# A change to a kernel

A Trainium2 kernel in raw Bass. Each change is traced through the code before it is run; then its result is given, and at the end why.

## The inputs

From the reference program:

~~~python
D_MODEL = 1024
BATCH = 1
SEQ = 128
DEPTH = 2
DEC_BATCH = 1
DEC_SEQ = 512
PAST_LEN = 256
GRID_W = 64
N_MIXERS = 2
N_GLA_LAYERS = (DEPTH + 1) // 2
N_DIFF_LAYERS = DEPTH // 2
GLA_HEADS = 4
GLA_DK = D_MODEL // 2 // GLA_HEADS
GLA_DV = D_MODEL // GLA_HEADS
GLA_HK = GLA_HEADS * GLA_DK
GLA_HV = GLA_HEADS * GLA_DV
GLA_RANK = 16
GLA_TAU = 16.0
GLA_CHUNK = 64
DIFF_HEADS = 8
DIFF_DH = D_MODEL // DIFF_HEADS // 2
DIFF_DV = 2 * DIFF_DH
ROPE_THETA = 10000.0
Q_BLOCK = 128
D_FF = (((8 * D_MODEL + 2) // 3 + 255) // 256) * 256
EPS = 1e-6
kernel_name = 'hybrid_gla_diffattn_diffusion_step'
_drawn_inputs = setup_inputs
def setup_inputs(seed: int = 0) -> dict:
    key = jax.random.key(seed)
    ks = iter(jax.random.split(key, 40))
    f32 = jnp.float32
    def nrm(shape, scale):
        return jax.random.normal(next(ks), shape, f32) * scale
    D = D_MODEL
    NG, ND = N_GLA_LAYERS, N_DIFF_LAYERS
    return {
        'x_prompt': nrm((BATCH, SEQ, D), 1.0),
        'x_sample': nrm((DEC_BATCH, DEC_SEQ, D), 1.0),
        'state_gla_fwd': nrm((DEC_BATCH, NG, GLA_HEADS, GLA_DK, GLA_DV), 1.0),
        'state_gla_bwd': nrm((DEC_BATCH, NG, GLA_HEADS, GLA_DK, GLA_DV), 1.0),
        'cache_diff_k': nrm((DEC_BATCH, ND, PAST_LEN, DIFF_HEADS, 2, DIFF_DH), 1.0),
        'cache_diff_v': nrm((DEC_BATCH, ND, PAST_LEN, DIFF_HEADS, DIFF_DV), 1.0),
        'c': nrm((DEC_BATCH, D), 1.0),
        'c_ctx': nrm((D,), 1.0),
        'w_ada': nrm((DEPTH, D, 6 * D), 0.5 * D ** -0.5),
        'b_ada': nrm((DEPTH, 6 * D), 0.01),
        'g_mix_norm': 1.0 + nrm((DEPTH, D), 0.02),
        'g_ffn_norm': 1.0 + nrm((DEPTH, D), 0.02),
        'w_gla_in': nrm((NG, D, 2 * GLA_HK + 2 * GLA_HV), D ** -0.5),
        'w_gla_g1': nrm((NG, 2, D, GLA_RANK), D ** -0.5),
        'w_gla_g2': nrm((NG, 2, GLA_RANK, GLA_HK), GLA_RANK ** -0.5),
        'b_gla_g': nrm((NG, 2, GLA_HK), 0.1),
        'g_gla_head': 1.0 + nrm((NG, GLA_DV), 0.02),
        'w_gla_out': nrm((NG, GLA_HV, D), GLA_HV ** -0.5),
        'w_diff_qkv': nrm((ND, D, 3 * D), D ** -0.5),
        'lam_q': nrm((ND, 2, DIFF_DH), 0.1),
        'lam_k': nrm((ND, 2, DIFF_DH), 0.1),
        'g_diff_head': 1.0 + nrm((ND, DIFF_DV), 0.02),
        'w_diff_out': nrm((ND, DIFF_HEADS * DIFF_DV, D), (DIFF_HEADS * DIFF_DV) ** -0.5),
        'w_ffn_gate': nrm((DEPTH, D, D_FF), D ** -0.5),
        'w_ffn_up': nrm((DEPTH, D, D_FF), D ** -0.5),
        'w_ffn_down': nrm((DEPTH, D_FF, D), D_FF ** -0.5),
        'g_final': 1.0 + nrm((D,), 0.02),
    }
def setup_inputs(seed=0):
    import zlib
    import numpy as np
    out = dict(_drawn_inputs(seed))
    spreads = {}
    factors = {'state_gla_fwd': 8.0,
     'state_gla_bwd': 8.0,
     'g_ffn_norm': 7.358,
     'g_gla_head': 8.0,
     'lam_k': 7.208,
     'g_diff_head': 64.0,
     'g_final': 7.78,
     'cache_diff_k': 3.278}
    for name, (base, spread) in spreads.items():
        noise = np.random.default_rng([zlib.crc32(name.encode()), seed]).standard_normal(out[name].shape)
        drawn = base * np.exp(spread * noise) if base else spread * noise
        out[name] = __import__('jax').numpy.asarray(drawn.astype(out[name].dtype))
    for name, factor in factors.items():
        out[name] = (out[name] * factor).astype(out[name].dtype)
    return out
~~~

## The kernel

This version passes the check below. Parts that the changes do not touch are left out, as marked.

~~~python
import math
from contextlib import ExitStack
import concourse.bass as bass
from concourse import mybir
F32 = mybir.dt.float32
F32R = mybir.dt.float32r
ALU = mybir.AluOpType
ACT = mybir.ActivationFunctionType
AX_X = mybir.AxisListType.X
P = 128
D = 1024
KD = D // P
# ... lines 13 to 18 left out
DEPTH = 2
GH, DK, DV = 4, 128, 256
RANK, TAU = 16, 16.0
CH = 64
NCH = T // CH
SCH = NS // CH
AH, DH = 8, 64
PAST = 256
KT = (PAST + T) // P
SK = PAST + NS
LAM_INIT = 0.8 - 0.6 * math.exp(-0.3)
FF = 2816
FT = FF // P
# ... lines 32 to 37 stand in the diff
FHALF = HT + 4
DIF_IN = FFN[0] + 2 * FHALF
DIF_OUT = DIF_IN + 3 * AH // 2
FFN[1] = DIF_OUT + 4
PAIRS = FFN[1] + 2 * FHALF
def head_unit(h, j):
    n = 3 * h + j
    return DIF_IN + n // 2, n % 2
def program(nc, x_prompt, x_sample, state_f, state_b, cache_k, cache_v, c, c_ctx, w_ada, b_ada, g_mix, g_ffn,
            w_in, w_g1, w_g2, b_g, g_head, w_out, w_qkv, lam_q, lam_k, g_dhead, w_dout, w_gate, w_up, w_down,
            g_final, consts, y_prompt, y_sample, new_f, new_b, new_k, new_v):
    ctx = ExitStack()
    with ctx:
# ... lines 51 to 53 left out
        def at(name, shape, dt, offset):
            n = 4
            for s in shape[1:]:
                n *= s
            assert offset + n <= nc.sbuf_usable_end, name
            return nc.alloc_sbuf_tensor_at(name, shape, dt, offset=offset), offset + n
        def keep(name, shape, dt=F32):
            t, cursor[0] = at(name, shape, dt, cursor[0])
            cursor[0] = (cursor[0] + 31) // 32 * 32
            return t
        def psum(name, shape):
            return ctx.enter_context(nc.psum_tensor(name, shape, F32))
        def sem(name):
            return ctx.enter_context(nc.semaphore(name))
        x = keep("x", [P, KD, T])
        h_at = cursor[0]
        h_hi = keep("h_hi", [P, KD, TW], F32R)
        h_lo = keep("h_lo", [P, KD, TW], F32R)
        raw_at, hi_at, lo_at = ([cursor[0] + (2 * i + s) * 4 * HT * P for s in range(2)] for i in range(3))
        w_raw = [keep(f"w_raw{s}", [P, HT * P]) for s in range(2)]
        w_hi = [keep(f"w_hi{s}", [P, HT * P], F32R) for s in range(2)]
        w_lo = [keep(f"w_lo{s}", [P, HT * P], F32R) for s in range(2)]
        ident = keep("ident", [P, P])
        ones = keep("ones", [P, P])
        mod_bias = keep("mod_bias", [P, 2 * 48])
# ... lines 79 to 86 stand in the diff
        a_raw = [keep(f"a_raw{s}", [P, 2, 512]) for s in range(4)]
        a_row = keep("a_row", [P, 512])
        area = cursor[0]
        def carve(start):
            here = [area + start]
            def take(name, shape, dt=F32):
# ... lines 93 to 98 stand in the diff
        o_buf = take("o_buf", [P, KD, T])
        take = carve(0)
        x_in = take("x_in", [P, NT, D])
        rows_a = take("rows_a", [2 * 48, P])
        rows_b = take("rows_b", [67, P])
        a_first_h, _ = at("a_first_h", [P, 5, 4 * 512], F32, h_at)
        take = carve(53 * KB)
        a_first_x = take("a_first_x", [P, KD - 5, 4 * 512])
        take = carve(20 * KB)
        sq_acc = take("sq_acc", [P, T])
        sq = [take(f"sq{s}", [P, T]) for s in range(2)]
        var = take("var", [P, T])
        rstd = take("rstd", [P, T])
# ... lines 112 to 115 left out
        take = carve(0)
# ... lines 117 to 120 left out
        take = carve(20 * KB)
        q_t = take("q_t", [P, T])
        k_t = take("k_t", [P, T])
        v_t = take("v_t", [P, T])
        v_tok = take("v_tok", [P, NT, DV])
        r_s = take("r_s", [P, 2, T])
        q_d = [take(f"q_d{d}", [P, T]) for d in range(2)]
        k_d = [take(f"k_d{d}", [P, T]) for d in range(2)]
        k_end = take("k_end", [P, NT, 2, DK])
        attn = take("attn", [P, T])
        state = take("state", [P, 2, 9, DV])
        state0 = take("state0", [P, 2, DV])
        za = [take(f"za{d}", [P, T]) for d in range(2)]
        zb = [take(f"zb{d}", [P, T]) for d in range(2)]
        o_tok = take("o_tok", [P, NT, DV])
        mask = take("mask", [P, 2, P])
# ... lines 137 to 147 stand in the diff
        o_f, o_sqr, o_var, o_inv = (take("o_f", [P, T]), take("o_sqr", [P, T]), take("o_var", [P, T]),
                                    take("o_inv", [P, T]))
        take = carve(43 * KB)
        q_hi = [take(f"q_hi{s}", [P, T], F32R) for s in range(2)]
        q_lo = [take(f"q_lo{s}", [P, T], F32R) for s in range(2)]
        kk_hi = [take(f"kk_hi{s}", [P, KT * P], F32R) for s in range(2)]
        kk_lo = [take(f"kk_lo{s}", [P, KT * P], F32R) for s in range(2)]
        vv = [take(f"vv{s}", [P, KT, P]) for s in range(2)]
        q_f, k_f, v_f = take("q_f", [P, T]), take("k_f", [P, T]), take("v_f", [P, T])
        wt = [take(f"wt{s}", [P, SK // P, 2 * P]) for s in range(2)]
        w_mapp, p1p = take("w_mapp", [P, P]), take("p1p", [P, P])
        stat = take("stat", [P, NT, 10])
        cos_t, sin_t = take("cos_t", [P, NS]), take("sin_t", [P, NS])
        rotated = [at(f"rotated{c}", [P, NS], F32, a_raw_at + 4 * NS * c)[0] for c in range(2)]
        roped = [at(f"roped{c}", [P, NS], F32, a_raw_at + 4 * NS * (2 + c))[0] for c in range(2)]
        def behind(unit_at, name, shape, dt=F32, skip=0):
            return at(name, shape, dt, unit_at + 4 * (KD + skip) * P)[0]
# ... lines 165 to 167 left out
        take = carve(0)
        y_tok = take("y_tok", [P, NT, D])
        take = carve(43 * KB)
# ... lines 171 to 175 left out
        misc = side[:, 1, :]
# ... lines 177 to 184 left out
        ada_mm, ada_row, ada_t, ada_mod = sem("ada_mm"), sem("ada_row"), sem("ada_t"), sem("ada_mod")
# ... lines 186 to 189 left out
        cond_zero, pick_ready = sem("cond_zero"), sem("pick_ready")
        rows_t, vecs_ready, cond_ready = sem("rows_t"), sem("vecs_ready"), sem("cond_ready")
# ... lines 192 to 226 left out
        def a_first(k):
            return a_first_h[:, k, :] if k < 5 else a_first_x[:, k - 5, :]
# ... lines 229 to 234 left out
        def step(h, name):
            if isinstance(h, int) and h == 0:
                return FIRST_STEPS.index(name)
            if isinstance(h, int) and h == GH:
# ... lines 239 to 256 left out
        buf2 = [work2, side[:, :, :], acc[1][:, :, :]]
        bufs = [b.rearrange("p b n -> p (b n)") for b in buf2]
        NB = len(bufs)
        turns_of = [(name, p + off) for p in range(-1, AH + 1) for name, off in RING if 0 <= p + off < AH]
        turn_no = {turn: i for i, turn in enumerate(turns_of)}
        buf_total = [len(range(b, len(turns_of), NB)) for b in range(NB)]
        def buf_of(h, name):
            return turn_no[name, h] % NB
        def count_of(h, name):
            return turn_no[name, h] // NB
        def live(h):
            return 0 <= h < AH
        ADA_TAIL = 16
        ADA_FFN = 17
# ... lines 271 to 276 stand in the diff
        @block.sync
        def _(sp):
            def load(pair, slot, src, kt=KD):
                if not (isinstance(pair, int) and pair == 0):
                    sp.wait_ge(lo_ready, unit(pair, slot) - 1)
                sp.dma_start(w_raw[slot][:, 0:kt * P].rearrange("p (k n) -> p k n", k=kt), src)\
                    .then_inc(raw_in[slot], 16)
            sp.dma_start(x_in[:, 0:NS // P, :], x_sample[0].rearrange("(t p) d -> p t d", p=P)).then_inc(x_land, 16)
            sp.dma_start(x_in[:, NS // P, :], x_prompt[0]).then_inc(x_land, 16)
            sp.dma_start(ident[:, :], consts[:, 0:P]).then_inc(const_in, 16)
            sp.dma_start(rows_b[51:59, :], c.rearrange("b (t p) -> (b t) p", p=P)).then_inc(row_in, 16)
            sp.dma_start(rows_b[59:67, :], c_ctx.rearrange("(t p) -> t p", p=P)).then_inc(row_in, 16)
            sp.dma_start(rows_b[0:16, :], g_mix.rearrange("l (t p) -> (l t) p", p=P)).then_inc(row_in, 16)
            sp.dma_start(rows_b[16:32, :], g_ffn.rearrange("l (t p) -> (l t) p", p=P)).then_inc(row_in, 16)
# ... lines 291 to 295 left out
            for k in range(KD):
                sp.dma_start(a_first(k), w_ada[0, k * P:(k + 1) * P, 0:4 * 512]).then_inc(a_first_in[k], 16)
# ... lines 298 to 308 left out
            def gla_head(h, first=False):
                if not first:
                    load(3 * h, 0, cols(w_in0, bass.ds(h * P, P)))
                    load(3 * h, 1, cols(w_in0, bass.ds(512 + h * P, P)))
                load(3 * h + 1, 0, cols(w_in0, bass.ds(1024 + h * DV, P)))
                load(3 * h + 1, 1, cols(w_in0, bass.ds(1024 + P + h * DV, P)))
                load(3 * h + 2, 0, cols(w_in0, bass.ds(2048 + h * DV, P)))
                load(3 * h + 2, 1, cols(w_in0, bass.ds(2048 + P + h * DV, P)))
# ... lines 317 to 319 left out
            def out_pairs(first, w):
                with sp.Fori(0, KD // 2) as i:
                    for s in range(2):
                        load(first + i, s, cols(w, bass.ds(i * 2 * P + s * P, P)))
            def ffn(layer):
                for half in range(2):
                    first = FFN[layer] + half * FHALF
                    with sp.Fori(0, HT) as i:
                        load(first + i, 0, cols(w_gate[layer], bass.ds(i * P + half * HT * P, P)))
                        load(first + i, 1, cols(w_up[layer], bass.ds(i * P + half * HT * P, P)))
                    down = w_down[layer, half * HT * P:(half + 1) * HT * P, :]
                    with sp.Fori(0, KD // 2) as i:
                        for s in range(2):
                            load(first + HT + i, s, cols(down, bass.ds(i * 2 * P + s * P, P), HT), HT)
# ... lines 334 to 355 left out
            with sp.Fori(1, KD // 2) as i:
                for s in range(2):
                    load(DIF_OUT + i, s, cols(w_dout0, bass.ds(i * 2 * P + s * P, P)))
# ... lines 359 to 369 left out
        def _(pool):
            def ada_block(b):
                layer = b // AB
                wl = w_ada[layer].rearrange("(k p) n -> p k n", p=P)
                for q in range(4):
                    if b > 4:
                        pool.wait_ge(ada_mm, 4 * b + q - 3)
                    pool.dma_start(a_raw[q][:, :, :], wl[:, 2 * q:2 * q + 2, bass.ds(b % AB * 512, 512)])\
# ... lines 378 to 381 left out
            for h in range(GH):
# ... lines 383 to 388 left out
                else:
                    pool.wait_ge(ada_mod, 4)
                pool.dma_start(state0[:, 0, :], state_f[0, 0, h]).then_inc(st_in, 16)
                pool.dma_start(state0[:, 1, :], state_b[0, 0, h]).then_inc(st_in, 16)
                if h >= 1:
                    for d, dst in ((0, new_f), (1, new_b)):
                        pool.wait_ge(st_upd, 2 * NDS * (h - 1) + NDS * (d + 1))
                        pool.dma_start(dst[0, 0, h - 1], state[:, d, 8, :]).then_inc(st_out[d], 16)
                for b in blocks[1:]:
                    ada_block(b)
            for d, dst in ((0, new_f), (1, new_b)):
                pool.wait_ge(st_upd, 2 * NDS * (GH - 1) + NDS * (d + 1))
                pool.dma_start(dst[0, 0, GH - 1], state[:, d, 8, :]).then_inc(st_out[d], 16)
            for b in range(ADA_TAIL, ADA_NORM2 + 1):
                ada_block(b)
            pool.wait_ge(unit_mm, unit(DIF_IN, 0))
            for dst, a in ((cos_t, 4 * P + T), (sin_t, 4 * P + T + NS)):
                pool.dma_start(dst[:, :], consts[:, a:a + dst.shape[1]]).then_inc(dif_in, 16)
# ... lines 407 to 437 left out
            ada_block(ADA_LAST)
# ... lines 439 to 443 left out
        def _(pe):
            def tile_products(slot, k, kt, hi, lo, out=None, more=0):
                out = acc[slot] if out is None else out
                for n, (w, a) in enumerate(((w_hi, hi), (w_hi, lo), (w_lo, hi))):
# ... lines 448 to 452 left out
            def gemm(pair, slot, kt, hi, lo, gaps={}, arrive=None, more=0, passed=False):
                pe.wait_ge(lo_ready, unit(pair, slot) + 1)
                if not (isinstance(pair, int) and pair == 0):
                    pe.wait_ge(acc_free[slot], pair)
                for k in range(kt):
                    if arrive:
                        arrive(k)
                    mm = tile_products(slot, k, kt, hi, lo, more=more)
# ... lines 461 to 467 left out
                pe.wait_ge(lo_ready, unit(pair, 1) + 1)
                for slot in range(2):
                    pe.wait_ge(acc_free[slot], pair)
                for k in range(KD):
                    arrive(k)
                    for slot in range(2):
                        mm = tile_products(slot, k, KD, h_hi_k, h_lo_k)
                        if k == KD - 1:
                            mm.then_inc(unit_mm, 1)
                    for f in gaps.get(k, ()):
                        f()
            def h_hi_k(k):
                return h_hi[:, k, :]
# ... lines 481 to 506 stand in the diff
                    mm = pe.matmul(out[:, 8 * j:8 * j + 8], a_row[:, j * P:(j + 1) * P], pick, start=True, stop=True)
                return mm
            pe.wait_ge(const_in, 16)
            pe.wait_ge(row_in, 16 * 9)
            pe.transpose(misc[:, 0:96], rows_a[:, :], ident[0:96, 0:96]).then_inc(rows_t, 1)
            pe.transpose(misc[:, 128:128 + 67], rows_b[:, :], ident[0:67, 0:67]).then_inc(rows_t, 1)
            def sum_squares(n):
                pe.wait_ge(sq_added, added_before(n + 1))
                parts = (sq_acc,) if n in LATE else (sq_acc, sq[(KD - 1) % 2])
                for part, squares in enumerate(parts):
                    if part:
                        pe.wait_ge(sq_ready, KD * (n + 1))
                    for s in range(2):
                        mm = pe.matmul(work2[:, s, 0:HALF], ones[:, :], squares[:, s * HALF:(s + 1) * HALF],
                                       start=(part == 0), stop=(part == len(parts) - 1))
                mm.then_inc(ss_mm, 1)
            def x_turn(k):
                if k >= 2:
                    pe.wait_ge(x_ready, 2 * (k - 1))
                for t in range(NT):
                    mm = pe.transpose(acc[k % 2][:, t // 4, (t % 4) * P:(t % 4 + 1) * P],
                                      x_in[:, t, k * P:(k + 1) * P], ident[:, :])
                mm.then_inc(x_tr, 1)
            def ada_first(k):
                if k == 0:
                    pe.wait_ge(cond_ready, 1)
# ... lines 533 to 539 stand in the diff
            pe.wait_ge(x_land, 32)
            for k in range(KD):
                x_turn(k)
                if 2 <= k < KD - 2:
                    ada_first(k - 2)
            pe.wait_ge(ones_set, 1)
            sum_squares(0)
            for k in range(KD - 4, KD):
                ada_first(k)
            pe.wait_ge(ada_row, 4)
            turn_first(acc[1][:, 0, :]).then_inc(ada_t, 4)
            def gates(h, d, name):
                if not (isinstance(h, int) and h == 0 and d == 0):
# ... lines 553 to 559 left out
            def five(h, name, pieces):
                pe.wait_ge(work_free, step(h, name))
                for t in range(NT):
                    mm = pe.transpose(work_t[:, t * P:(t + 1) * P], pieces(t), ident[:, :])
# ... lines 564 to 589 left out
            def outputs(h, part):
# ... lines 591 to 594 left out
                for t in (range(4) if part == 0 else (4,)):
                    r = t % 4
                    inter = [(d, cc) for d in range(2) for cc in range(2) if state_in(d, 2 * t + cc) is not None]
                    pe.matmul(work[:, r, :], attn[:, t * P:(t + 1) * P], v_tok[:, t, :], start=True, stop=False,
                              skip_group_check=True)
                    for i, (d, cc) in enumerate(inter):
                        mm = pe.matmul(work[cc * CH:(cc + 1) * CH, r, :],
                                       q_d[d][:, t * P + cc * CH:t * P + (cc + 1) * CH],
                                       state_in(d, 2 * t + cc), start=False, stop=(i == len(inter) - 1),
                                       skip_group_check=True)
# ... lines 605 to 621 left out
            def gla_head(h):
                first = isinstance(h, int) and h == 0
# ... lines 624 to 668 left out
            ada_block(ADA_TAIL)
# ... lines 670 to 672 left out
            ada_turn(ADA_TAIL)
# ... lines 674 to 687 left out
            def ffn(layer, n, beside=None, blocks=({}, {})):
                for half in range(2):
# ... lines 690 to 693 left out
                    if half == 0:
                        pe.wait_ge(sh_lo, LATE[n] + 1)
                        up(0, ({6: [lambda: sum_squares(n)]},
                               {2: [lambda: ada_block(beside)], 6: [lambda: ada_turn(beside)]} if beside else {}),
# ... lines 698 to 720 left out
            ada_whole(ADA_NORM2)
            def begin(h, name):
# ... lines 723 to 725 left out
                elif b == 1:
                    pe.wait_ge(ada_mod, ADA_NORM2 + 1)
# ... lines 728 to 762 left out
            def turn(h, name, tiles):
                out = begin(h, name)
                for t, tile in enumerate(tiles):
                    mm = pe.transpose(out[:, t * P:(t + 1) * P], tile, ident[:, :])
# ... lines 767 to 873 left out
            ada_block(ADA_LAST)
            out_steps(0, KD - 1, KD)
            ada_turn(ADA_LAST)
# ... lines 877 to 880 left out
            for k in range(KD):
# ... lines 882 to 884 left out
                for t in range(NT):
                    mm = pe.transpose(acc[k % 2][:, t // 4, (t % 4) * P:(t % 4 + 1) * P], y_t[k % 2][:, t * P:(t + 1) * P],
                                      ident[:, :])
                mm.then_inc(y_mm, 1)
        @block.scalar
        def _(act):
            def split_hi(pair, slot, kt=KD):
                act.wait_ge(raw_in[slot], 16 * (pair + 1))
                if not (isinstance(pair, int) and pair == 0):
                    act.wait_ge(unit_mm, unit(pair, slot) - 1)
                act.activation(w_hi[slot][:, 0:kt * P], w_raw[slot][:, 0:kt * P], ACT.Copy).then_inc(hi_ready, 1)
# ... lines 896 to 911 left out
                act.activation(y, y, ACT.Exp, scale=-0.5).then_inc(y0_ready, 1)
            def modulate(n):
                l, part = n // 2, n % 2
                act.wait_ge(gain_ready, 2 * (n + 1))
                for k in range(KD):
                    sh = l * 48 + (3 * part) * 8 + k
                    act.wait_ge(xn_ready, KD * WHOLE[n] + k + 1)
                    if k >= 2:
                        act.wait_ge(h_ready, KD * n + k - 1)
                    act.activation(h_f[k % 2][:, 0:NS], x_n[k % 2][:, 0:NS], ACT.Identity,
                                   bias=mods[:, sh, 0:1], scale=gain[:, n, 0, k:k + 1]).then_inc(hf_ready, 1)
                    act.activation(h_f[k % 2][:, NS:T], x_n[k % 2][:, NS:T], ACT.Identity,
                                   bias=mods[:, sh, 1:2], scale=gain[:, n, 1, k:k + 1]).then_inc(hf_ready, 1)
# ... lines 925 to 936 stand in the diff
                act.activation(x[:, k, NS:T], acc[k % 2][:, 1, 0:NP], ACT.Copy).then_inc(x_ready, 1)
                squares(0, k, lambda: act.wait_ge(x_ready, 2 * k + 2))
            norm_inv_sqrt(0, 0)
            split_hi(0, 0)
            act.wait_ge(g1_in, 16 * 2)
            act.activation(g1_hi[:, :, :], g1_raw[:, :, :], ACT.Copy).then_inc(g1h, 1)
            modulate(0)
            act.wait_ge(zero_set, 2)
            act.wait_ge(g1_mm, 1)
            act.activation(z1[0:2 * RANK, :].rearrange("p (s n) -> p s n", s=2), acc[1][0:2 * RANK, :, 0:HALF],
                           ACT.Copy).then_inc(z1_ready, 1)
            def gate_logs(h, d, name):
                i = 2 * h + d
                act.wait_ge(work_mm, step(h, name) + 1)
                if not (isinstance(h, int) and h == 0):
                    act.wait_ge(work_mm, step(h - 1, ("Tf", "Tb")[d]) + 1)
                act.activation(za[d][:, :].rearrange("p (s n) -> p s n", s=2), work2[:, :, 0:HALF], ACT.Identity,
                               bias=vecs[:, bias_col(h, d)]).then_inc(work_free, 1)
# ... lines 955 to 959 left out
                act.activation(zb[d][:, :], zb[d][:, :], ACT.Ln, bias=1.0).then_inc(z_step, 1)
# ... lines 961 to 967 left out
            def read_acc(pair, slot, dst, func, src=None):
                src = acc[slot] if src is None else src
                act.wait_ge(unit_mm, unit(pair, slot) + 1)
                return act.activation(dst.rearrange("p (s n) -> p s n", s=2), src[:, :, 0:HALF], func)\
                    .then_inc(acc_free[slot], 1)
            def k_end_read(h, d, name):
                act.wait_ge(work_mm, step(h, name) + 1)
                if isinstance(h, int) and h == 0 and d == 0:
                    act.wait_ge(zero_set, 3)
                for cc in range(2):
                    rows = slice(cc * CH, (cc + 1) * CH)
                    op = act.activation(k_end[rows, :, cc, :], work_t[rows, :].rearrange("p (t n) -> p t n", t=NT),
                                        ACT.Copy)
                op.then_inc(work_free, 1)
            def o_squares(h, part):
                act.wait_ge(work_free, step(h, "Oa" if part == 0 else "Ob") + 1)
                for t in (range(4) if part == 0 else (4,)):
                    if NT * (h - 1) + t:
                        act.wait_ge(o_sq, NT * (h - 1) + t)
                    act.activation(sq_dump[:, :], o_tok[:, t, :], ACT.Square, accum_out=small[:, t:t + 1])\
# ... lines 988 to 993 left out
            def gla_head(h):
                first = isinstance(h, int) and h == 0
# ... lines 996 to 1004 left out
                read_acc(p, 0, q_t[:, :], ACT.Copy)
# ... lines 1006 to 1012 left out
                read_acc(p, 1, k_t[:, :], ACT.Copy)
# ... lines 1014 to 1017 left out
                read_acc(p + 1, 0, v_t[:, :], ACT.Copy)
# ... lines 1019 to 1022 left out
                read_acc(p + 1, 1, v_t[:, :], ACT.Copy)
# ... lines 1024 to 1028 left out
                read_acc(p + 2, 0, r_s[:, 0, :], ACT.Silu)
                read_acc(p + 2, 1, r_s[:, 1, :], ACT.Silu)
# ... lines 1031 to 1033 left out
            def first_o_hi(k, name):
                act.wait_ge(work_free, step(k // 2 + 1, name) + 1)
                act.activation(h_hi[:, k, 0:T], o_buf[:, k, :], ACT.Copy).then_inc(oh_ready, 1)
# ... lines 1037 to 1043 left out
            ada_rows(ADA_TAIL)
            first_o_hi(KD - 2, "OT0")
            first_o_hi(KD - 1, "OT1")
            def scaled_hi(n, k, first):
# ... lines 1048 to 1053 left out
                act.activation(h_hi[:, k, 0:NS], x[:, k, 0:NS], ACT.Copy, scale=gain[:, n, 0, k:k + 1])
                act.activation(h_hi[:, k, NS:T], x[:, k, NS:T], ACT.Copy, scale=gain[:, n, 1, k:k + 1]).then_inc(hh_ready, 1)
            def projection(first, n, begun=False):
# ... lines 1057 to 1068 left out
                act.activation(h_hi[:, :, T:T + 2], mods[:, sh:sh + KD, :], ACT.Copy).then_inc(sh_hi, 1)
# ... lines 1070 to 1076 left out
            def ffn(layer, n, m, last_split, beside=None, blocks=({}, {})):
                for half in range(2):
                    first = FFN[layer] + half * FHALF
                    done = HT * (2 * layer + half)
                    def up(i, last, before=None, after=None):
# ... lines 1082 to 1087 left out
                        for a, b, v in ((0, NS, 0), (NS, T, 1)):
                            op = act.activation(silu_g[:, a:b], gate_n[:, a:b], ACT.Silu, bias=shift_w[:, 0, v:v + 1])
                        op.then_inc(silu_ready, 1)
                        act.wait_ge(hidf_ready, done + i + 1)
                        act.activation(hid_hi[:, bass.ds(i, 1), :].rearrange("p a n -> p (a n)"), hid_f[:, :],
                                       ACT.Copy).then_inc(hidh_ready, 1)
# ... lines 1094 to 1097 left out
                    if half == 0:
# ... lines 1099 to 1101 left out
                        def power():
                            act.wait_ge(ln_ready, m + 1)
                            act.activation(rstd[:, :], rstd[:, :], ACT.Exp, scale=-0.5).then_inc(y0_ready, 1)
                            if beside:
                                ada_rows(beside)
# ... lines 1107 to 1134 left out
            ada_rows(ADA_NORM2)
# ... lines 1136 to 1146 left out
            def unit_read(h, j):
# ... lines 1148 to 1159 left out
                dst, src = (q_f, k_f, v_f)[j], acc[1 if h == 0 and j == 1 else 0]
                act.activation(dst[:, :].rearrange("p (s n) -> p s n", s=2), src[:, :, 0:HALF], ACT.Copy,
                               scale=-DH ** -0.5 if j == 0 else 1.0).then_inc(acc_free[slot], 1)
            def v_copy(h):
# ... lines 1164 to 1169 left out
                free(act.activation(vv[h % 2][:, 2:, :].rearrange("p t n -> p (t n)"), out[:, 0:T], ACT.Copy), h, "VT")
            def past_hi(h):
# ... lines 1172 to 1174 left out
                act.activation(kk_hi[h % 2][:, 0:PAST], out[:, 0:PAST], ACT.Copy).then_inc(kc_hi, 1)
            def q_hi_part(h):
# ... lines 1177 to 1179 left out
                act.activation(q_hi[h % 2][:, :], q_f[:, :], ACT.Copy).then_inc(qs_hi, 1)
            def k_hi_part(h):
# ... lines 1182 to 1184 left out
                act.activation(kk_hi[h % 2][:, PAST:], k_f[:, :], ACT.Copy).then_inc(ks_hi, 1)
            def exps(h, q, m):
# ... lines 1187 to 1195 left out
                free(act.activation((w_map, p1)[m][q % 2][:, :], bufs[buf_of(h, name)][:, 0:SK], ACT.Exp,
                                    bias=stat[:, q, m:m + 1], scale=-1.0, accum_out=stat[:, q, 4 + m:5 + m]), h, name)
            def prompt_exps(h):
# ... lines 1199 to 1204 left out
                for m in range(2):
                    op = act.activation((w_mapp, p1p)[m][:, :], buf2[buf_of(h, "SP")][:, m, 0:P], ACT.Exp,
                                        bias=stat[:, 4, m:m + 1], scale=-1.0, accum_out=stat[:, 4, 4 + m:5 + m])
                free(op, h, "SP")
            def scaled(h, q):
# ... lines 1210 to 1213 left out
                act.activation(w[:, :], w[:, :], ACT.Copy, scale=stat[:, q, 6:7]).then_inc(t_ready[q], 1)
            def w_read(h, q):
# ... lines 1216 to 1218 left out
                op = act.activation(wt[q // 2][:, :, (q % 2) * P:(q % 2 + 1) * P],
                                    out[:, 0:SK].rearrange("p (t n) -> p t n", n=P), ACT.Copy)
                if q:
                    free(op, h, f"T{q}")
            def prompt_w_read(h):
                if not live(h):
                    return
                free(act.activation(wtp[:, :], done(h, "T0")[:, SK:SK + P], ACT.Copy), h, "T0")
            def o_read(h, pp):
# ... lines 1228 to 1232 left out
                op = act.activation(o_f[:, 2 * pp * P:2 * (pp + 1) * P], out[:, 0:2 * P], ACT.Copy)
                if pp:
                    op = act.activation(o_f[:, NS:T], out[:, 512:512 + P], ACT.Copy)
# ... lines 1236 to 1252 left out
            def o_hi(k):
                act.wait_ge(ob_ready, k + 1)
                act.wait_ge(unit_mm, unit(DIF_OUT, 0))
                act.activation(h_hi[:, k, 0:T], o_buf[:, k, :], ACT.Copy).then_inc(oh_ready, 1)
# ... lines 1257 to 1304 left out
            ada_rows(ADA_LAST)
# ... lines 1306 to 1308 left out
            for k in range(KD):
                act.wait_ge(y_mm, k + 1)
                act.activation(y_tok[:, 0:NS // P, k * P:(k + 1) * P],
                               acc[k % 2][:, 0, :].rearrange("p (t n) -> p t n", n=P), ACT.Copy).then_inc(y_copied, 1)
                act.activation(y_tok[:, NS // P, k * P:(k + 1) * P], acc[k % 2][:, 1, 0:P], ACT.Copy)\
                    .then_inc(y_copied, 1)
        @block.vector
        def _(dve):
# ... lines 1317 to 1320 left out
            def add_squares(n, k):
# ... lines 1322 to 1326 left out
                dve.tensor_tensor(sq_acc[:, :], sq_acc[:, :], sq[k % 2][:, :], ALU.add).then_inc(sq_added, 1)
            def variance(n, v):
                dve.wait_ge(ss_mm, n + 1)
                dve.tensor_scalar(v.rearrange("p (s n) -> p s n", s=2), work2[:, :, 0:HALF], 1.0 / D, EPS,
                                  ALU.mult, ALU.add).then_inc(var_ready, 1)
            def newton_step(m, v, y, t):
# ... lines 1333 to 1338 left out
                dve.scalar_tensor_tensor(out=y, in0=t, scalar=1.5, in1=y, op0=ALU.add, op1=ALU.mult)\
                    .then_inc(newton, 1)
            def mods_ready(blocks):
                dve.wait_ge(ada_mod, blocks)
            def gains(n):
# ... lines 1344 to 1347 left out
                for v in range(2):
                    dve.scalar_tensor_tensor(out=gain[:, n, v, :], in0=mods[:, sc:sc + KD, v], scalar=1.0,
                                             in1=vecs[:, g0:g0 + KD], op0=ALU.add, op1=ALU.mult)\
                        .then_inc(gain_ready, 1)
            def x_norm(n, m, k):
                dve.wait_ge(newton, 3 * m + 3)
                if k >= 2:
                    dve.wait_ge(hf_ready, 2 * (KD * WHOLE[n] + k - 1))
                dve.tensor_tensor(x_n[k % 2][:, :], x[:, k, :], rstd[:, :], ALU.mult).then_inc(xn_ready, 1)
            def modulate(n, m, begun=0):
                for k in range(KD + 1):
                    if begun <= k < KD:
                        x_norm(n, m, k)
                    if k >= 1:
                        dve.wait_ge(hh_ready, KD * n + k)
# ... lines 1363 to 1373 stand in the diff
            dve.tensor_copy(mod_bias[:, :], misc[:, 0:96]).then_inc(vecs_ready, 1)
            dve.tensor_copy(vecs[:, :], misc[:, 128:128 + 67]).then_inc(vecs_ready, 1)
            for k in range(1, KD):
# ... lines 1377 to 1383 stand in the diff
            dve.wait_ge(g1h, 1)
            dve.tensor_tensor(g1_lo[:, :, :], g1_raw[:, :, :], g1_hi[:, :, :].bitcast(F32), ALU.subtract)\
                .then_inc(g1l, 1)
            dve.wait_ge(ada_mm, 16)
            dve.tensor_copy(a_row[:, :], misc).then_inc(ada_row, 4)
            for k in range(2):
                x_norm(0, 0, k)
            dve.wait_ge(ada_t, 4)
            for b in range(4):
                dve.tensor_tensor(mods[:, 4 * b:4 * b + 4, :],
                                  acc[1][:, 0, 0:32].rearrange("p (j b v) -> p b j v", b=4, v=2)[:, b],
                                  mod_bias[:, 4 * b:4 * b + 4].unsqueeze(2).to_broadcast([P, 4, 2]), ALU.add).then_inc(ada_mod, 1)
            gains(0)
            modulate(0, 0, 2)
            def log_decay(h, d):
# ... lines 1399 to 1405 left out
                src, dst = (za[d][:, :], zb[d][:, :]) if d == 0 else (za[d][:, ::-1], zb[d][:, ::-1])
                dve.tensor_tensor_scan(dst, chunk_mask[:, :], src, 0.0, ALU.mult, ALU.add).then_inc(scanned, 1)
            def decayed(h, d):
# ... lines 1409 to 1412 left out
                if not (isinstance(h, int) and h == 0):
# ... lines 1414 to 1421 left out
                dve.tensor_tensor(za[d][:, :].rearrange("p (n c) -> p n c", c=CH),
                                  k_d[d][:, :].rearrange("p (n c) -> p n c", c=CH),
                                  decay[:, d, :].unsqueeze(2).to_broadcast([P, NCH, CH]), ALU.mult)\
                    .then_inc(ke_ready, 1)
            def masked(h, d, name):
                dve.wait_ge(work_mm, step(h, name) + 1)
                dst = attn if d == 0 else zb[1]
                dve.tensor_tensor(dst[:, :].rearrange("p (t n) -> p t n", t=NT),
                                  work_t.rearrange("p (t n) -> p t n", t=NT),
                                  mask[:, d, :].unsqueeze(1).to_broadcast([P, NT, P]), ALU.mult)\
# ... lines 1432 to 1435 left out
                dve.tensor_tensor(attn[:, :], attn[:, :], zb[1][:, :], ALU.add).then_inc(attn_ready, 1)
# ... lines 1437 to 1440 left out
            def states(h, d, between={}):
# ... lines 1442 to 1444 left out
                for i, n in enumerate((DS_F, DS_B)[d]):
# ... lines 1446 to 1450 left out
                    else:
                        if number:
                            dve.wait_ge(st_upd, number)
                        dve.scalar_tensor_tensor(out=state_out(d, n), in0=before, scalar=decay[:, d, n:n + 1],
                                                 in1=spare[:, i % 2, :], op0=ALU.mult, op1=ALU.add)\
# ... lines 1456 to 1463 left out
            def o_norm(h):
# ... lines 1465 to 1467 left out
                dve.tensor_scalar(v, small[:, 0:NT], 1.0 / DV, EPS, ALU.mult, ALU.add).then_inc(on_step, 1)
# ... lines 1469 to 1474 left out
                dve.scalar_tensor_tensor(out=y, in0=t, scalar=1.5, in1=y, op0=ALU.add, op1=ALU.mult)\
# ... lines 1476 to 1480 left out
            def o_gate(h, j, name):
# ... lines 1482 to 1485 left out
                dve.scalar_tensor_tensor(out=o_buf[:, 2 * g + j, :], in0=work_t, scalar=vecs[:, G_GH + j:G_GH + j + 1],
                                         in1=r_s[:, j, :], op0=ALU.mult, op1=ALU.mult).then_inc(work_free, 1)
            def gla_head(h):
# ... lines 1489 to 1503 left out
                ada_mods(blocks[0])
# ... lines 1505 to 1512 left out
                ada_mods(blocks[1])
# ... lines 1514 to 1519 left out
                ada_mods(blocks[2])
# ... lines 1521 to 1538 left out
            def add_to_x(pair, slot, k, part):
                dve.wait_ge(unit_mm, unit(pair, slot) + 1)
                g = part * 8 + k
                one = bass.ds(g, 1) if not isinstance(g, int) else slice(g, g + 1)
                xk = x[:, k, :] if isinstance(k, int) else x[:, bass.ds(k, 1), :].rearrange("p a n -> p (a n)")
                for half, lo, hi, v in ((0, 0, HALF, 0), (1, HALF, NS, 0), (1, NS, T, 1)):
                    op = dve.scalar_tensor_tensor(out=xk[:, lo:hi],
                                                  in0=acc[slot][:, half, lo - half * HALF:hi - half * HALF],
                                                  scalar=mods[:, one, v], in1=xk[:, lo:hi],
                                                  op0=ALU.mult, op1=ALU.add)
                op.then_inc(acc_free[slot], 1)
            def scaled_lo(n, k):
                dve.wait_ge(hh_ready, KD * n + k + 1)
                for a, b, v in ((0, NS, 0), (NS, T, 1)):
                    op = dve.scalar_tensor_tensor(out=h_lo[:, k, a:b], in0=x[:, k, a:b], scalar=gain[:, n, v, k:k + 1],
# ... lines 1554 to 1559 stand in the diff
                    add_to_x(first + k // 2, k % 2, k, l * 6 + 2)
                for i in range(last):
                    if not (begun and i == 0):
                        split_lo(first + i, 1)
                    split_lo(first + i + 1, 0)
                    if i == 0:
                        mods_ready(AB * l + 6)
# ... lines 1567 to 1574 stand in the diff
                dve.tensor_tensor(h_lo[:, :, T:T + 2], mods[:, sh:sh + KD, :], h_hi[:, :, T:T + 2].bitcast(F32), ALU.subtract)\
                    .then_inc(sh_lo, 1)
                add(KD - 2)
                split_lo(first + last + 1, 0)
                for k in range(KD - 1):
                    scaled_lo(n, k)
                add_squares(n, KD - 2)
                add(KD - 1)
                split_lo(first + last + 1, 1)
                scaled_lo(n, KD - 1)
                add_squares(n, KD - 1)
            def ffn(layer, n, m, last_split, beside=None, blocks=({}, {})):
                for half in range(2):
                    first = FFN[layer] + half * FHALF
                    done = HT * (2 * layer + half)
                    def unscaled(i, slot, dst):
                        dve.wait_ge(unit_mm, unit(first + i, slot) + 1)
                        dve.tensor_copy(shift_w[:, slot, :], acc[slot][:, 1, HALF:HALF + 2])
                        dve.tensor_tensor(dst[:, :].rearrange("p (s n) -> p s n", s=2), acc[slot][:, :, 0:HALF],
                                          rstd[:, :].rearrange("p (s n) -> p s n", s=2), ALU.mult).then_inc(acc_free[slot], 1)
                    def first_up():
# ... lines 1596 to 1600 left out
                        if beside:
                            ada_mods(beside)
                        unscaled(0, 1, up_n)
                        finish(0)
                    def finish(i):
                        dve.wait_ge(acc_free[1], first + i + 1)
                        dve.wait_ge(silu_ready, done + i + 1)
                        for a, b, v in ((0, NS, 0), (NS, T, 1)):
                            op = dve.scalar_tensor_tensor(out=hid_f[:, a:b], in0=up_n[:, a:b], scalar=shift_w[:, 1, v:v + 1],
                                                          in1=silu_g[:, a:b], op0=ALU.add, op1=ALU.mult)
# ... lines 1611 to 1613 left out
                        dst = hid_lo[:, bass.ds(i, 1), :].rearrange("p a n -> p (a n)")
                        up_part = hid_hi[:, bass.ds(i, 1), :].rearrange("p a n -> p (a n)").bitcast(F32)
                        dve.tensor_tensor(dst, hid_f[:, :], up_part, ALU.subtract).then_inc(hidl_ready, 1)
                    def up(i, last, b=None):
# ... lines 1618 to 1620 left out
                        if b:
                            ada_mods(b)
# ... lines 1623 to 1649 left out
            projection(GLA_OUT, 0, 1, ADA_TAIL, begun=True)
# ... lines 1651 to 1653 left out
            ada_mods(ADA_NORM2)
# ... lines 1655 to 1662 left out
            dve.tensor_reduce(small[:, 32:34], lam_in[:, 0, :].rearrange("p (m d) -> p m d", m=2), AX_X, ALU.add)\
                .then_inc(lam_step, 1)
            dve.tensor_scalar(small[:, 36:37], vecs[:, G_DH:G_DH + 1], 1.0 - LAM_INIT, None, ALU.mult)\
# ... lines 1666 to 1692 left out
            def rope_add(h, c):
# ... lines 1694 to 1696 left out
                dve.tensor_tensor((q_f, k_f)[c][:, 0:NS], roped[c][:, :], rotated[c][:, :], ALU.add)\
# ... lines 1698 to 1724 left out
            def maxima(h, q, m):
                if not live(h):
                    return
                dve.tensor_reduce(stat[:, q, m:m + 1], done(h, f"S{q}{m}")[:, 0:SK], AX_X, ALU.min)\
                    .then_inc(mx_done[q][m], 1)
            def prompt_maxima(h):
# ... lines 1731 to 1733 left out
                dve.tensor_reduce(stat[:, 4, 0:2], buf2[buf_of(h, "SP")][:, :, 0:P], AX_X, ALU.min).then_inc(mxp_done, 1)
# ... lines 1735 to 1742 left out
            def combine(h, q):
# ... lines 1744 to 1748 left out
                dve.scalar_tensor_tensor(out=w[:, :], in0=p[:, :], scalar=stat[:, q, 8:9], in1=w[:, :],
                                         op0=ALU.mult, op1=ALU.add).then_inc(w_ready[q], 1)
            def o_variance(h):
# ... lines 1752 to 1754 left out
                free(dve.tensor_scalar(o_var[:, :].rearrange("p (s n) -> p s n", s=2), buf2[buf_of(h, "SS")][:, :, 0:HALF],
                                       1.0 / (2 * DH), EPS, ALU.mult, ALU.add), h, "SS")
# ... lines 1757 to 1819 left out
            ada_mods(ADA_LAST)
# ... lines 1821 to 1825 left out
            for k in range(KD):
                if k >= 2:
                    dve.wait_ge(y_mm, k - 1)
                dve.scalar_tensor_tensor(out=y_t[k % 2][:, :], in0=x[:, k, :], scalar=vecs[:, G_FIN + k:G_FIN + k + 1],
# ... lines 1830 to 1833 left out
_OUTS = [(1, NP, D), (1, NS, D), (1, 1, GH, DK, DV), (1, 1, GH, DK, DV), (1, 1, NP, AH, 2, DH), (1, 1, NP, AH, 2 * DH)]
# ... lines 1835 to 1867 left out
~~~

## The check

Each version is built for the chip and then run in the instruction-level simulator with its race detector on. The run must end, and the outputs must be finite and agree with the reference within bounds. A version can fail by a data race, a semaphore race, a deadlock, NaN or inf, wrong values, a read of memory that it has not written, or a refusal by the build. The simulator fills memory that was never written with NaN and refuses most reads of bytes that still belong to an earlier tile.

## Change 1, to the kernel above

~~~diff
--- before.py
+++ after.py
@@ -32,6 +32,7 @@
 HT = FT // 2
 AB = 12
 CG = 32
+CW = 24
 GLA_IN = 0
 GLA_OUT = GLA_IN + 3 * GH
 FFN = [GLA_OUT + 4, 0]
@@ -79,8 +80,8 @@
         vecs = keep("vecs", [P, 67])
         mods = keep("mods", [P, 2 * 48, 2])
         gain = keep("gain", [P, 4, 2, KD])
-        cond = keep("cond", [P, KD, CG])
-        row_pick = keep("row_pick", [P, 2])
+        cond = keep("cond", [P, KD, CG + CW])
+        row_pick = keep("row_pick", [P, CG])
         lam_neg = keep("lam_neg", [P, 1])
         small = keep("small", [P, 64])
         a_raw_at = cursor[0]
@@ -93,6 +94,7 @@
                 t, here[0] = at(name, shape, dt, here[0])
                 here[0] = (here[0] + 31) // 32 * 32
                 return t
+            take.here = here
             return take
         G_MIX, G_FFN, G_FIN, B_G, G_GH, G_DH, C_S, C_P = 0, 16, 32, 40, 48, 50, 51, 59
         take = carve(0)
@@ -137,11 +139,12 @@
         chunk_mask = take("chunk_mask", [P, T])
         z1 = take("z1", [P, T])
         g2 = take("g2", [P, 2, 512])
+        g1_at = take.here[0]
         g1_raw = take("g1_raw", [P, KD, 2 * RANK])
         g1_hi = take("g1_hi", [P, KD, 2 * RANK], F32R)
         g1_lo = take("g1_lo", [P, KD, 2 * RANK], F32R)
         decay = take("decay", [P, 2, NCH])
-        sq_dump = take("sq_dump", [P, DV])
+        sq_dump, _ = at("sq_dump", [P, DV], F32, g1_at)
         take = carve(20 * KB)
         w_map = [take(f"w_map{s}", [P, SK]) for s in range(2)]
         p1 = [take(f"p1{s}", [P, SK]) for s in range(2)]
@@ -271,6 +274,13 @@
         ADA_UP = [{3: 18, 6: 19}, {0: 20, 4: 21}]
         ADA_NORM2 = 22
         ADA_LAST = 23
+        ADA_GROUPS = [(4, ADA_TAIL), (ADA_TAIL + 1, ADA_NORM2), (ADA_LAST, ADA_LAST)]
+        def ada_group(b):
+            return next((lo, hi) for lo, hi in ADA_GROUPS if lo <= b <= hi)
+        def ada_ends(b):
+            return ada_group(b)[1] == b
+        def cond_at(k, place):
+            return cond[:, k, CW - 2 * place:CW - 2 * place + CG]
         def ada_blocks_of(h):
             return [4 + 3 * h + j for j in range(3)]
         block = ctx.enter_context(nc.Block())
@@ -481,26 +491,29 @@
             def h_lo_k(k):
                 return h_lo[:, k, :]
             def ada_sums(b, out):
+                lo, hi = ada_group(b)
                 for q in range(4):
                     pe.wait_ge(a_in[q], 16 * (b - 3))
                 for j in range(2):
                     for q in range(4):
-                        mm = pe.matmul(out[q * CG:(q + 1) * CG, 0:512], cond[:, 2 * q + j, :], a_raw[q][:, j, :],
-                                       start=(j == 0), stop=(j == 1))
+                        mm = pe.matmul(out[q * CG:(q + 1) * CG, 0:512], cond_at(2 * q + j, b - lo), a_raw[q][:, j, :],
+                                       start=(b == lo and j == 0), stop=(b == hi and j == 1), skip_group_check=True)
                 return mm
             def ada_block(b):
-                pe.wait_ge(ada_mod, b)
+                if ada_group(b)[0] == b:
+                    pe.wait_ge(ada_mod, b)
                 ada_sums(b, misc).then_inc(ada_mm, 4)
             def ada_turn(b):
+                if not ada_ends(b):
+                    return
                 pe.wait_ge(ada_row, b + 1)
-                if b == 4:
-                    pe.wait_ge(pick_ready, 1)
-                turn_sums(misc).then_inc(ada_t, 1)
-            def turn_sums(out):
+                pe.wait_ge(pick_ready, 1)
+                lo, hi = ada_group(b)
+                n = 2 * (hi + 1 - lo)
                 for j in range(4):
-                    mm = pe.matmul(out[:, 2 * j:2 * j + 2], a_row[:, j * P:(j + 1) * P], row_pick[:, :],
+                    mm = pe.matmul(misc[:, n * j:n * (j + 1)], a_row[:, j * P:(j + 1) * P], row_pick[:, 0:n],
                                    start=True, stop=True)
-                return mm
+                mm.then_inc(ada_t, n // 2)
             def turn_first(out):
                 pick = ident[:, :].rearrange("p (b r) -> p b r", r=CG)[:, :, 0:2]
                 for j in range(4):
@@ -533,7 +546,7 @@
                     pe.wait_ge(vecs_ready, 2)
                 pe.wait_ge(a_first_in[k], 16)
                 for b in range(4):
-                    mm = pe.matmul(misc[b * CG:(b + 1) * CG, :], cond[:, k, :], a_first(k)[:, b * 512:(b + 1) * 512],
+                    mm = pe.matmul(misc[b * CG:(b + 1) * CG, :], cond_at(k, 0), a_first(k)[:, b * 512:(b + 1) * 512],
                                    start=(k == 0), stop=(k == KD - 1))
                 if k == KD - 1:
                     mm.then_inc(ada_mm, 16)
@@ -925,12 +938,14 @@
                     act.wait_ge(hf_ready, 2 * (KD * WHOLE[n] + k + 1))
                     act.activation(h_hi[:, k, 0:T], h_f[k % 2][:, :], ACT.Copy).then_inc(hh_ready, 1)
             def ada_rows(b):
+                if not ada_ends(b):
+                    return
                 act.wait_ge(ada_mm, 4 * b + 4)
-                act.activation(a_row[:, :], misc, ACT.Copy).then_inc(ada_row, 1)
+                act.activation(a_row[:, :], misc, ACT.Copy).then_inc(ada_row, b + 1 - ada_group(b)[0])
             act.wait_ge(vecs_ready, 2)
             act.wait_ge(cond_zero, 1)
-            act.activation(cond[:, :, 0], vecs[:, C_S:C_S + KD], ACT.Silu)
-            act.activation(cond[:, :, 1], vecs[:, C_P:C_P + KD], ACT.Silu).then_inc(cond_ready, 1)
+            act.activation(cond[:, :, CW], vecs[:, C_S:C_S + KD], ACT.Silu)
+            act.activation(cond[:, :, CW + 1], vecs[:, C_P:C_P + KD], ACT.Silu).then_inc(cond_ready, 1)
             for k in range(KD):
                 act.wait_ge(x_tr, k + 1)
                 act.activation(x[:, k, 0:NS], acc[k % 2][:, 0, :], ACT.Copy).then_inc(x_ready, 1)
@@ -1363,11 +1378,15 @@
                         dve.tensor_tensor(h_lo[:, k - 1, 0:T], h_f[(k - 1) % 2][:, :], h_hi[:, k - 1, 0:T].bitcast(F32),
                                           ALU.subtract).then_inc(h_ready, 1)
             def ada_mods(b):
-                dve.wait_ge(ada_t, b + 1)
-                dst = mods[:, 4 * b:4 * b + 4, :] if isinstance(b, int) else mods[:, bass.ds(4 * b, 4), :]
-                bias = mod_bias[:, 4 * b:4 * b + 4] if isinstance(b, int) else mod_bias[:, bass.ds(4 * b, 4)]
-                dve.tensor_tensor(dst, misc[:, 0:8].rearrange("p (j v) -> p j v", v=2),
-                                  bias.unsqueeze(2).to_broadcast([P, 4, 2]), ALU.add).then_inc(ada_mod, 1)
+                if not ada_ends(b):
+                    return
+                lo, hi = ada_group(b)
+                n = hi + 1 - lo
+                dve.wait_ge(ada_t, hi + 1)
+                dve.tensor_tensor(mods[:, 4 * lo:4 * hi + 4, :].rearrange("p (b j) v -> p b j v", j=4),
+                                  misc[:, 0:8 * n].rearrange("p (j b v) -> p b j v", j=4, v=2),
+                                  mod_bias[:, 4 * lo:4 * hi + 4].rearrange("p (b j) -> p b j", j=4).unsqueeze(3)
+                                  .to_broadcast([P, n, 4, 2]), ALU.add).then_inc(ada_mod, n)
             dve.memset(cond[:, :, :], 0.0).then_inc(cond_zero, 1)
             dve.memset(ones[:, :], 1.0).then_inc(ones_set, 1)
             dve.wait_ge(rows_t, 2)
@@ -1377,7 +1396,7 @@
                 add_squares(0, k)
             variance(0, var[:, :])
             dve.wait_ge(const_in, 16)
-            dve.tensor_reduce(row_pick[:, :], ident[:, :].rearrange("p (q r) -> p r q", r=CG)[:, 0:2, :], AX_X, ALU.add)\
+            dve.tensor_reduce(row_pick[:, :], ident[:, :].rearrange("p (q r) -> p r q", r=CG), AX_X, ALU.add)\
                 .then_inc(pick_ready, 1)
             newton_step(0, var[:, :], rstd[:, :], sq[0][:, :])
             split_lo(0, 0)
@@ -1554,6 +1573,8 @@
                                                   in1=h_hi[:, k, a:b].bitcast(F32), op0=ALU.mult, op1=ALU.subtract)
                 op.then_inc(h_ready, 1)
             def projection(first, l, n, beside=None, begun=False):
+                if beside:
+                    ada_mods(beside)
                 gains(n)
                 last = KD // 2 - 1
                 def add(k):
@@ -1567,8 +1588,6 @@
                     for s in range(2):
                         add(2 * i + s)
                         add_squares(n, 2 * i + s)
-                    if beside and i == 0:
-                        ada_mods(beside)
                 split_lo(first + last, 1)
                 dve.wait_ge(sh_hi, LATE[n] + 1)
                 sh = l * 48 + 24
~~~

### Trace

1. The diff, in order.
   - `CW = 24` is new. `cond` grows from [P, 8, 32] to [P, 8, 56], and `row_pick` from [P, 2] to [P, 32].
   - `take.here` is exposed. `sq_dump` leaves the carve and is placed at `g1_at`, the offset of `g1_raw`.
   - `ADA_GROUPS` = (4..16), (17..22), (23..23), with `ada_group`, `ada_ends` and `cond_at`.
   - PE: `ada_sums` accumulates a whole group in `misc`. `ada_block` waits on `ada_mod` only at a group's start. `ada_turn` runs only at a group's end, with `n` columns per j. `turn_sums` goes away. The first blocks use `cond_at(k, 0)`.
   - Scalar: `ada_rows` runs at group ends and increments by the group size. The silu columns move to 24 and 25.
   - Vector: `ada_mods` runs once per group over `misc[:, 0:8*n]`. The `row_pick` reduce keeps all 32 rows. `projection` calls `ada_mods(beside)` first.

2. Space. `cond` adds 8*24*4 = 768 bytes. `row_pick` goes from 8 bytes (padded to 32) to 128, adding 96. All of `area` therefore moves by 864 bytes. The GLA carve loses `sq_dump`, 1024 bytes, so its end falls by 160. From the visible shapes (T = 640), that carve ends near 20480 + 86112 bytes before the change, and the attention carve near 43 KiB + 57056 = 101088, which is smaller and so closes. The carve at lines 171-175 is left out, so its total cannot be formed. This stays a small risk.

3. Does `sq_dump` over `g1_raw` lose live data? `g1_raw` is 8*32*4 = 1024 bytes and `sq_dump` is 256*4 = 1024, so it does not spill into `g1_hi`. `take` rounds `here[0]` after `g2`, so `g1_at` is `g1_raw`'s own offset. `g1_raw` is written by a DMA, for which Scalar waits with `act.wait_ge(g1_in, 16 * 2)`. It is read by Scalar (`g1_hi`) and by Vector (`g1_lo`, which increments `g1l`). `sq_dump` is written by Scalar in `o_squares`, after `act.wait_ge(g1_mm, 1)` on the same queue. The gate product that raises `g1_mm` consumes `g1_lo`; its wait is among the omitted lines, but a product of `g1_lo` needs `g1l`. `o_squares` also waits on `work_free`, a head later. Closed.

4. Does the sliding stationary window stay inside `cond` and land right? `cond_at(k, place)` starts at 24 - 2*place and is 32 wide. Place 0: columns 24..55, data in local columns 0 and 1. Place 6: 12..43, data in local 12 and 13. Place 12 (b = 16): 0..31, data in local 24 and 25. All bounds hold within 56. Every other column is zero from `dve.memset(cond[:, :, :], 0.0)`, ordered by `cond_zero`; the silu writes precede `cond_ready`. Closed.

5. Does the accumulation keep its sums? Block 4, j = 0: `start=True` for q = 0..3, outputs at partitions 0, 32, 64 and 96 with M = 32. The Trainium skill's PSUM page says that `first_mm` clears bits of the bank only over the quadrants written, so the four q do not disturb each other. Block 4 j = 1 and blocks 5..16 have start false. All 512 columns of each quadrant have their bits set, so they add; rows of other places receive exact zeros. The last stop is at b = 16, j = 1. Group 23 alone has start at j = 0 and stop at j = 1.

6. Does anything else write `misc` while a group is open? `misc` is `side[:, 1, :]`. The printed GLA and FFN work uses `work`, `work2`, `work_t` and `acc`; the row transposes into `misc` and the first blocks come before block 4. The ring of `side` as a buffer belongs to the attention, where `begin` for b == 1 waits `ada_mod` at ADA_NORM2 + 1 = 23, the end of group two. Block 23 waits `ada_mod` 23 and comes in the output projection, as before. `spare` is defined in omitted lines; no printed line places it in bank 1 of `side`. Closed on the printed lines.

7. Counts. `ada_mm`: 16, then 4 per block, 68 after block 16; `ada_rows(16)` waits 68. `ada_row`: 4 + 13 = 17; `ada_turn(16)` waits 17. `ada_t`: 4 + 26//2 = 17; `ada_mods` waits 17. `ada_mod`: 4 + 13 = 17; block 17 waits 17. Second group: 92, 23, 23, 23. Third: 96, 24, 24, 24. Pool's wait for b = 5, 4b + q - 3 = 17..20, is met by 20 after block 4 and needs no mod. All agree.

8. Turn arithmetic. `row_pick[p, r]` is 1 where p % 32 == r. With n = 26, j = 3 writes columns 78..103 of one bank. Column n*j + 2*place + v holds block lo + place, tile j, row v. `ada_mods` reads `(j b v)` with j = 4, v = 2, hence b = 13, and writes `mods[:, 16:68]` as (b j) v. The bias is [P, 13, 4, 1] broadcast to [P, 13, 4, 2]. That is three free dims beside the partition; the skill gives `tensor_tensor` three 3-D patterns and carries the partition count separately, so it is legal. One operand is in PSUM, within the limit.

9. Are the mods late for a reader? Heads need only blocks 0..3. `add_to_x` of the first projection needs blocks 4 and 5, `gains(1)` needs 8 and 9. Both now follow `ada_mods(16)` on Vector, and `mods_ready` supplies the wait on `ada_mod` for the adds. Layer 1's first norm needs blocks 12..15, ready at 17; its gate blocks 16 and 17 and norm scale 20 and 21 are ready at 23.

10. Does the earlier `ada_mods` deadlock? It waits for PE's `ada_turn(16)`, which waits for Scalar's `ada_rows(16)`, which waits for `ada_block(16)`. PE issues that block first, then lines 670-672, then the turn. With `begun=True` the first output pair's splits precede `projection`, so a first-pair gemm there needs nothing later on Vector. Scalar's `ada_rows(ADA_TAIL)` also stands before its projection. Only something beyond the first pair at 670-672 could close a cycle, and those lines are left out.

11. Orders on `a_row` and `misc`. Scalar overwrites `a_row` at 92 on `ada_mm`, raised by a PE product after the turn for 16; the skill says matmuls complete in program order. The turn overwrites `misc` only after `ada_row`, and the next group only after `ada_mod`. No bank conflict.

12. Could `ada_group` receive a loop register? The heads' loop lines are left out, but `o_buf[:, 2 * g + j, :]` and `if NT * (h - 1) + t:` use plain integers, which fits unrolled heads. Likewise no printed line still calls `turn_sums`.

13. Weighing. No printed line produces a fault. The riskiest new access is the long accumulation in `misc` across thirteen blocks; it closes by start only at b == lo and by the wait on `ada_mod` at group starts. Residual risks are the unseen FFN carve and lines 670-672. The forecast is a pass.

Verdict before the run: it passes the check (chance of passing: 82 in 100).

### Result

The version passed the check. It also gave the right result on a Trainium2 chip.

## Why change 1 passed

A near version deadlocked:

~~~text
DeadlockException: Deadlock detected!
simulate(): machine quiescent with 8 timeline(s) still parked — deadlock:
  Core 0: DVE waits for an instruction of its own.
  The program has branches, so an instruction said to be still to come may never run.
  Core 0: DVE is stuck at I-12552 (TensorScalarPtr, kernel.py:1364): ada_mod (Sem122) is 4 and must be >= 10. DVE I-12569 (TensorTensor, kernel.py:1386) would add 13, but comes 13 instructions after this wait, on the same engine; 2 more instructions would add to it.
[cut]
~~~

From that version to this one:

~~~diff
--- before.py
+++ after.py
@@ -1574,4 +1574,6 @@
                 op.then_inc(h_ready, 1)
             def projection(first, l, n, beside=None, begun=False):
+                if beside:
+                    ada_mods(beside)
                 gains(n)
                 last = KD // 2 - 1
@@ -1587,6 +1589,4 @@
                         add(2 * i + s)
                         add_squares(n, 2 * i + s)
-                    if beside and i == 0:
-                        ada_mods(beside)
                 split_lo(first + last, 1)
                 dve.wait_ge(sh_hi, LATE[n] + 1)
~~~

The place that the near version broke was Vector's program order in `projection`. After the change, `ada_mod` stays at 4 from the first blocks until the group 4..16 is closed: `ada_mods` returns at once unless `ada_ends(b)`, and then does `.then_inc(ada_mod, n)` with n = 13. So every Vector wait on `ada_mod` between 5 and 17 must stand behind `ada_mods(16)` on Vector's own queue.

In this version `projection` begins with `if beside: ada_mods(beside)`, before `gains(n)` and before `mods_ready(AB * l + 6)`, which asks for 6. The increment takes `ada_mod` from 4 to 17, and both waits are met.

The near version called `gains(n)` first and `ada_mods(beside)` only after the adds of i == 0. Its message says Vector is stuck at a TensorScalarPtr with "ada_mod (Sem122) is 4 and must be >= 10", and that the TensorTensor adding 13 "comes 13 instructions after this wait, on the same engine". That fits the gain of norm 1, whose scale columns are blocks 8 and 9, so 10 blocks are needed (the wait line inside `gains` is not printed). The rule comes from the code and the message: an in-order queue cannot pass a wait whose only supply stands later on it.

The trace in hindsight. The forecast was right. Steps 9 and 10 decided it: step 9 puts the norm and add waits behind `ada_mods(16)`, step 10 follows its supply back through Scalar and PE. Step 10 rested on left-out lines and the pass settles that no cycle lies there. Step 13 leaves a risk out of its weighing: it names "The riskiest new access is the long accumulation", but the near run shows that the order of `ada_mods` against `gains` alone could deadlock the kernel. Step 7's counts recompute: 68, 17, 17, 17, then 92 and 23, then 96 and 24. Step 8's 26 columns per j and 78..103 hold. Steps 2, 3, 6 and 12 also leaned on left-out lines; the pass settles the space total and the writers of `misc` for the simulator, and the chip run gave the right result.

To carry over. When several increments of a semaphore are merged into one at the end of a group, check for each wait on an intermediate value that the merged increment does not come later on the waiting engine's own queue.
